# A change to a kernel

A Trainium2 kernel in Tile for eight cores. Each change is traced through the code before it is run; then its result is given, and at the end why.

## The inputs

From the reference program:

~~~python
D_MODEL = 2048
BATCH = 1
SEQ = 512
DEPTH = 1
HEAD_DIM = 128
MIX_W = D_MODEL
RET_HEADS = (MIX_W // 2) // HEAD_DIM
RET_W = RET_HEADS * HEAD_DIM
RET_CHUNK = 128
DSA_HEADS = (MIX_W // 2) // HEAD_DIM
DSA_KV_HEADS = 2
DSA_W = DSA_HEADS * HEAD_DIM
DSA_KV_W = DSA_KV_HEADS * HEAD_DIM
IDX_HEADS = 16
IDX_DIM = 64
TOPK_MAX = 256
Q_BLOCK = 128
D_FF = 4 * D_MODEL
N_MOD = 6
IN_SPLITS = (RET_W, RET_W, RET_W, RET_W,
             DSA_W, DSA_KV_W, DSA_KV_W,
             IDX_HEADS * IDX_DIM, IDX_DIM, IDX_HEADS)
IN_WIDTH = sum(IN_SPLITS)
EPS = 1e-6
kernel_name = "hybrid_retention_dsa_adaln_block"
_drawn_inputs = setup_float32
def setup_float32(seed: int = 0) -> dict:
    key = jax.random.key(0)
    ks = jax.random.split(key, 16)
    nrm = jax.random.normal
    f32 = jnp.float32
    return {
        "x": nrm(ks[0], (BATCH, SEQ, D_MODEL), f32),
        "c": nrm(ks[1], (BATCH, D_MODEL), f32),
        "w_ada": nrm(ks[2], (DEPTH, D_MODEL, N_MOD * D_MODEL), f32) * (0.5 * D_MODEL ** -0.5),
        "b_ada": nrm(ks[3], (DEPTH, N_MOD * D_MODEL), f32) * 0.01,
        "norm1_g": 1.0 + 0.02 * nrm(ks[4], (DEPTH, D_MODEL), f32),
        "norm2_g": 1.0 + 0.02 * nrm(ks[5], (DEPTH, D_MODEL), f32),
        "w_in": nrm(ks[6], (DEPTH, D_MODEL, IN_WIDTH), f32) * (D_MODEL ** -0.5),
        "ret_beta": 1.0 + 0.02 * nrm(ks[7], (DEPTH, RET_W), f32),
        "q_norm_g": 1.0 + 0.02 * nrm(ks[8], (DEPTH, HEAD_DIM), f32),
        "k_norm_g": 1.0 + 0.02 * nrm(ks[9], (DEPTH, HEAD_DIM), f32),
        "idx_k_norm_g": 1.0 + 0.02 * nrm(ks[10], (DEPTH, IDX_DIM), f32),
        "dsa_beta": 1.0 + 0.02 * nrm(ks[11], (DEPTH, DSA_W), f32),
        "w_out": nrm(ks[12], (DEPTH, MIX_W, D_MODEL), f32) * (MIX_W ** -0.5),
        "w_mlp1": nrm(ks[13], (DEPTH, D_MODEL, D_FF), f32) * (D_MODEL ** -0.5),
        "w_mlp2": nrm(ks[14], (DEPTH, D_FF, D_MODEL), f32) * (D_FF ** -0.5),
    }
def setup_float32(seed=0):
    import zlib
    import numpy as np
    out = dict(_drawn_inputs(seed))
    spreads = {}
    factors = {'b_ada': 3.281,
     'norm1_g': 8.0,
     'norm2_g': 21.226,
     'ret_beta': 36.558,
     'q_norm_g': 8.0,
     'k_norm_g': 8.0,
     'idx_k_norm_g': 8.0,
     'dsa_beta': 25.912}
    for name, (base, spread) in spreads.items():
        noise = np.random.default_rng([zlib.crc32(name.encode()), seed]).standard_normal(out[name].shape)
        drawn = base * np.exp(spread * noise) if base else spread * noise
        out[name] = __import__('jax').numpy.asarray(drawn.astype(out[name].dtype))
    for name, factor in factors.items():
        out[name] = (out[name] * factor).astype(out[name].dtype)
    return out
def setup_inputs():
    return {k: jnp.asarray(v).astype(jnp.bfloat16) for k, v in setup_float32(0).items()}
~~~

## The kernel

This version passes the check below. Parts that the changes do not touch are left out, as marked.

~~~python
import numpy as np
import ml_dtypes
from concourse import bass, mybir
BF = mybir.dt.bfloat16
F16 = mybir.dt.float16
F32 = mybir.dt.float32
OP = mybir.AluOpType
AF = mybir.ActivationFunctionType
AX = mybir.AxisListType
ENG = mybir.EngineType
EPS = 1e-6
NEG = -1e30
LOW = -3e38
A8 = ("core_a", "core_b", "hbm")
def input_shard_spec():
    return {
        "w_out": (None, None, A8),
        "w_mlp1": (None, None, A8),
        "w_mlp2": (None, None, A8),
    }
def _tables():
    f4, bf, f2 = np.float32, ml_dtypes.bfloat16, np.float16
# ... lines 23 to 74 left out
def kernel(tc, ins, outs):
# ... lines 76 to 93 left out
    ):
        def T(shape, dt, name, pool_=per):
            return pool_.tile(shape, dt, name=name)
        def acc(name="acc"):
            return psa.tile([128, 512], F32, name=name, tag="acc")
        def scp(name="scp", dt=F32):
            return pss.tile([128, 512], dt, name=name, tag="sc")
        def mps(name="mps", dt=F32):
            return psm.tile([128, 512], dt, name=name, tag="m")
        def view(base, off, shape, dt):
            n = int(np.prod(shape[1:])) * (2 if dt == F32 else 1)
            ap = base[:, off : off + n]
            ap = ap if dt == BF else ap.bitcast(dt)
            if len(shape) == 3:
                ap = ap.rearrange("p (a b) -> p a b", a=shape[1])
            return ap
        arena = T([128, 32768], BF, "arena")
        U = [T([128, 4096], BF, f"U{h}") for h in range(2)]
        wout = T([128, 16, 256], BF, "wout")
        x = [arena[:, 2048 * q : 2048 * (q + 1)].rearrange("p (a d) -> p a d", a=4) for q in range(4)]
        xT = arena[:, 8192:16384].rearrange("p (k t) -> p k t", k=16)
        aoff = [(12288, 8192, 0, 4096), (16384, 20480, 24576, 28672)]
        aAG = [[arena[:, o : o + 4096].rearrange("p (r f) -> p r f", r=8) for o in aoff[h]] for h in range(2)]
        slotAG = [arena[:, 16384 + 2048 * h : 18432 + 2048 * h].rearrange("p (r f) -> p r f", r=8) for h in range(2)]
        slot16 = [slotAG[h].bitcast(F16) for h in range(2)]
        yrAG = [arena[:, 24576 + 2048 * h : 26624 + 2048 * h].rearrange("p (r f) -> p r f", r=8) for h in range(2)]
        ydAG = [arena[:, 28672 + 2048 * h : 30720 + 2048 * h].rearrange("p (r f) -> p r f", r=8) for h in range(2)]
        uAG = [U[h][:].rearrange("p (r f) -> p r f", r=8) for h in range(2)]
        outAG = [[U[h][:, 2048 * t : 2048 * (t + 1)].rearrange("p (r f) -> p r f", r=8) for t in range(2)] for h in range(2)]
# ... lines 123 to 128 left out
        wi1t = [b1.tile([128, 3, 4, 128], BF, name=f"wi1_{q}", offset=3072 * q) for q in range(4)]
        wad = [b1.tile([128, 16, 256], BF, name=f"wad{i}", offset=12288 + 8192 * i) for i in range(2)]
        wi2 = [b2.tile([128, 16, 128], BF, name=f"wi2_{i}", offset=4096 * i) for i in range(4)]
        xg = b2.tile([128, 16, 512], BF, name="xg", offset=16384)
        order = tc.manual_schedule(engines={ENG.SP, ENG.PE, ENG.DVE, ENG.Activation, ENG.Pool})
        with order, tc.collective(
            replica_groups=[list(range(8))],
            shared_outs=[arena[:, 16384:], arena[:, 0:16384], U[0][:], U[1][:], sc1AG[:], sh1AG[:], sh2AG[:]]
            + [t[:] for t in a2aO + ssqAG + [a2aQ]],
            sems=32,
        ) as cc:
            nsem = [0]
            def AG(out, in_, pat="R p f -> S p R f"):
                s = cc.sems[nsem[0]]
                nsem[0] += 1
                inc = cc.remote_dma_broadcast_einops(out, in_, remote_sem=s, repeat=pat)
                cc.wait_inc(s, inc, acquire=[out])
            def A2A(out, in_):
                s = cc.sems[nsem[0]]
                nsem[0] += 1
                inc = cc.remote_dma_broadcast_einops(out, in_, remote_sem=s, rearrange="R p S f -> S p R f")
                cc.wait_inc(s, inc, acquire=[out])
            def after(ins_, dep):
                tc.add_manual_dep(ins_.ins, dep.ins.name, mybir.DependencyInfo(mybir.DependencyClass.Sync, mybir.DependencyReason.DATA))
# ... lines 153 to 163 left out
            D = T([128, 512], F32, "D")
# ... lines 165 to 175 left out
            def load_ada(m, tile):
                return sp(out=tile[:], in_=wada[:, :, bass.ds(pid * 256 + m * 2048, 256)])
            def load_x(q):
                return sp(out=x[q], in_=xin[:, :, 512 * q : 512 * (q + 1)])
            def load_wi1(q):
                ks = slice(4 * q, 4 * q + 4)
                sp(out=wi1t[q][:, 0], in_=win[:, ks, bass.ds(pid * 128 + 5632, 128)])
                sp(out=wi1t[q][:, 1], in_=win[:, ks, bass.ds(soff, 128)])
                sp(out=wi1t[q][:, 2], in_=win[:, ks, bass.ds(pid * 128 + 4096, 128)])
            def load_wi2(i, kh):
                ks = slice(8 * kh, 8 * kh + 8)
                return sp(out=wi2[i][:, ks, :], in_=win[:, ks, bass.ds(pid * 128 + 1024 * i, 128)])
            load_ada(1, wad[0])
# ... lines 189 to 217 left out
            onesA = T([128, 128], F32, "onesA")
            warm = arena[:, 24576:25088]
            dve.memset(warm, 0.0)
            def warmup(n):
                ps = mps("warm")
                for _ in range(n):
                    pe.matmul(ps[:], warm[:, 0:128], warm, start=True, stop=True)
# ... lines 225 to 236 left out
            dve.tensor_tensor(chl[:, :, 1], cs[:], chl[:, :, 0], op=OP.subtract)
            colps = mps("colps", BF)
            pe.transpose(colps[:, 0:16], rowsA[:], idb[0:16, 0:16])
            for j in range(2):
# ... lines 241 to 247 left out
            def ada(m, wt_):
                ps = mps("adaps")
                for j in range(2):
                    for k in range(16):
                        pe.matmul(ps[:, 2 * j : 2 * j + 2], wt_[:, k, 128 * j : 128 * (j + 1)], chl[:, k, :], start=k == 0, stop=k == 15)
                sb = rot.tile([128, 4], F32, name="adasb", tag="adasb")
                dve.tensor_copy(sb[:], ps[:, 0:4])
                for j in range(2):
                    r_ = dve.scalar_tensor_tensor(mods[:, m, j : j + 1], sb[:, 2 * j : 2 * j + 1], cols[:, 16 + 6 * j + m : 17 + 6 * j + m], sb[:, 2 * j + 1 : 2 * j + 2], op0=OP.add, op1=OP.add)
                return r_
            m1 = ada(1, wad[0])
            AG(sc1AG[:], mods[:, 1, :])
            after(load_x(1), m1)
# ... lines 261 to 280 left out
            gpf = T([128, 16], F32, "gpf")
            psG, p_iq, p_sl, p_dq = acc("psG"), acc("p_iq"), acc("p_sl"), acc("p_dq")
            def xt(q):
                for kk in range(4):
                    k = 4 * q + kk
                    ps = scp("xtp", BF)
                    for a in range(4):
                        pe.transpose(ps[:, 128 * a : 128 * (a + 1)], x[q][:, a, 128 * kk : 128 * (kk + 1)], idb)
                    if kk % 2 == 0:
                        dve.tensor_copy(xT[:, k, :], ps[:])
                    else:
                        act.copy(xT[:, k, :], ps[:])
            ssq = T([128, 4], F32, "ssq")
            x2d = arena[:, 0:4096].rearrange("p (q a d) -> p a q d", q=2, a=4)
            def squares(aa):
                for a in aa:
                    junk = view(arena, 20480, [128, 1024], BF).rearrange("p (q d) -> p q d", q=2)
                    act.activation(junk, x2d[:, a], AF.Square, accum_out=ssq[:, a : a + 1])
            def gram(q):
                for k in range(4 * q, 4 * q + 4):
                    for a in range(4):
                        xa = xT[:, k, 128 * a : 128 * (a + 1)]
                        pe.matmul(psG[:, 128 * a : 128 * (a + 1)], xa, xa, start=(k == 8 and a == 0), stop=(k == 15 and a == 3))
            wlo = [view(U[1], 2048 * c, [128, 16, 128], F16) for c in range(2)]
            wd = b1.tile([128, 16, 128], F16, name="wd", offset=28672)
            whp = view(arena, 28672, [128, 32, 128], F16)
            def prep(q):
                for k in range(4 * q, 4 * q + 4):
                    w = wi1t[q]
                    wh = whp[:, 2 * k : 2 * k + 2, :]
                    act.activation(wh, w[:, 0:2, k % 4, :], AF.Copy, scale=gp[:, k : k + 1])
                    for c in (1, 0):
                        dve.scalar_tensor_tensor(wlo[c][:, k, :], w[:, c, k % 4, :], (gp, gpf)[c][:, k : k + 1], wh[:, c, :], op0=OP.mult, op1=OP.subtract)
            def mm_sl(q):
                for k in range(4 * q, 4 * q + 4):
                    pe.matmul(p_sl[:], wlo[1][:, k, :], xT[:, k, :], start=k == 0, stop=k == 15)
            def mm_hi(q):
                for k in range(4 * q, 4 * q + 4):
                    pe.matmul(p_iq[:], whp[:, 2 * k, :], xT[:, k, :], start=k == 0, stop=False)
            def mm_lo(q):
                for k in range(4 * q, 4 * q + 4):
                    pe.matmul(p_iq[:], wlo[0][:, k, :], xT[:, k, :], start=False, stop=False)
            def mk_wd(q):
                for k in range(4 * q, 4 * q + 4):
                    dve.tensor_scalar(wd[:, k, :], wi1t[k // 4][:, 2, k % 4, :], gp[:, k : k + 1], None, op0=OP.mult)
            def mm_dq(q):
                for k in range(4 * q, 4 * q + 4):
                    pe.matmul(p_dq[:], wd[:, k, :], xT[:, k, :], start=k == 0, stop=False)
            def make_xg(q):
                for k in range(4 * q, 4 * q + 4):
                    dve.tensor_scalar(xg[:, k, :], xT[:, k, :], gp[:, k : k + 1], None, op0=OP.mult)
            dg0 = view(arena, 4096, [128, 4, 128], F32)
            dg = T([128, 4, 128], F32, "dg")
            ms = T([128, 4], F32, "ms")
            rms_b, rms2 = (view(U[0], 1024 * i, [128, 512], F32) for i in range(2))
            xt(0)
            dve.scalar_tensor_tensor(gp[:], sc1AG[:].rearrange("p r j -> p (r j)"), 1.0, n1c, op0=OP.add, op1=OP.mult)
            dve.tensor_scalar(gpf[:], gp[:], ff, None, op0=OP.mult)
            sh1 = T([128, 16, 2], BF, "sh1")
            sh1f = sh1AG[:].rearrange("p r j -> p (r j)")
            bias = T([128, 7], F32, "bias")
            rb16 = T([128, 512], BF, "rb16")
            dgb = T([128, 5, 128], BF, "dgb")
            def biases(lo, blocks):
                n = len(blocks)
                ps = mps("biasps")
                for i, w in enumerate(blocks):
                    for k in range(16):
                        pe.matmul(ps[:, 2 * i : 2 * i + 2], w(k), sh1[:, k, :], start=k == 0, stop=k == 15)
                sb = rot.tile([128, 8], F32, name="biassb", tag="biassb")
                dve.tensor_copy(sb[:, 0 : 2 * n], ps[:, 0 : 2 * n])
                sv = sb[:, 0 : 2 * n].rearrange("p (i two) -> p i two", two=2)
                dve.tensor_tensor(bias[:, lo : lo + n], sv[:, :, 0], sv[:, :, 1], op=OP.add)
            def w1col(c):
                return lambda k: wi1t[k // 4][:, c, k % 4, :]
            prep(0)
            warmup(8)
            xt(1)
            warmup(2)
            mm_sl(0)
            prep(1)
            mm_hi(0)
            squares((0, 1))
            make_xg(0)
            m0 = ada(0, wad[1])
            AG(sh1AG[:], mods[:, 0, :])
            make_xg(1)
            mm_sl(1)
            xt(2)
            squares((2, 3))
            mm_lo(0)
            gram(2)
            prep(2)
            act.activation(onesA[:], ones32[:], AF.Copy, scale=A1)
            act.activation(idA2[:], id32[:], AF.Copy, scale=A2)
            mm_hi(1)
            xt(3)
            mm_sl(2)
            gram(3)
            dve.tensor_copy(sh1[:, :, 0], sh1f)
            dve.tensor_tensor(sh1[:, :, 1], sh1f, sh1[:, :, 0], op=OP.subtract)
            rmsps = mps("rmsps")
            for a in range(4):
                dve.scalar_tensor_tensor(dg0[:, a, :], psG[:, 128 * a : 128 * (a + 1)], ssq[:, a : a + 1], id32[:], op0=OP.add, op1=OP.mult)
            prep(3)
            biases(0, [w1col(c) for c in range(3)])
            dve.tensor_tensor(bias[:, 1:2], bias[:, 1:2], f1, op=OP.mult)
            for h in range(2):
                sl_ = slice(256 * h, 256 * (h + 1))
                pe.matmul(rmsps[:, sl_], ones32[:], dg0[:, 2 * h : 2 * h + 2, :].rearrange("p a d -> p (a d)"), start=True, stop=True)
                act.activation(rms_b[:, sl_], rmsps[:, sl_], AF.Ln, scale=1.0 / 2048, bias=epsc[:])
                act.activation(rms_b[:, sl_], rms_b[:, sl_], AF.Exp, scale=0.5)
                dve.tensor_scalar(rms2[:, sl_], rmsps[:, sl_], 1.0 / 2048, EPS, op0=OP.mult, op1=OP.add)
            mm_lo(1)
            mm_sl(3)
            pss_ = [scp("msq_s0"), scp("msq_s1")]
            p_qk = [None, None]
            def gen_qk():
                for i in range(2):
                    p_qk[i] = acc(f"p_qk{i}")
                    for k in range(16):
                        pe.matmul(p_qk[i][:], wi2[i][:, k, :], xg[:, k, :], start=k == 0, stop=False)
                        yield
            g_qk = gen_qk()
            def fill(g, n):
                for _ in range(n):
                    if next(g, "end") == "end":
                        return
            slot_in = [view(arena, 256 * h, [128, 256], F16) for h in range(2)]
            a2aI = [view(U[0], 2048 + 768 * h, [128, 8, 48], F32) for h in range(2)]
            a2aQI = view(U[0], 3584, [128, 8, 32], F32)
            def own(ap):
                return ap.rearrange("p (b s j) -> p b s j", b=2, s=8)
            def tmp(name, bufs=2):
                return rot.tile([128, 256], F32, name=name, tag=name, bufs=bufs)
            class H:
                pass
            P = [H(), H()]
            def half(h):
                return slice(256 * h, 256 * (h + 1))
            def slot1a(h):
                o = P[h]
                o.vs = tmp("vs")
                dve.scalar_tensor_tensor(o.vs[:], rms_b[:, half(h)], bias[:, 1:2], p_sl[:, half(h)], op0=OP.mult, op1=OP.add)
                o.sq = tmp("sq")
                act.activation(o.sq[:], o.vs[:], AF.Square)
            def slot1c(h):
                pe.matmul(pss_[h][:, 0:256], idA2[:], rms2[:, half(h)], start=True, stop=False)
            def slot1b(h):
                pe.matmul(pss_[h][:, 0:256], onesA[:], P[h].sq[:], start=False, stop=True)
            def rs_of(ps):
                m2 = tmp("m2")
                act.activation(m2[:], ps[:, 0:256], AF.Ln)
                act.activation(m2[:], m2[:], AF.Exp, scale=-0.5)
                return m2
            def slot2(h):
                o = P[h]
                m2 = rs_of(pss_[h])
                sv = tmp("sv", 1)
                dve.scalar_tensor_tensor(sv[:], o.vs[:], sgn, m2[:], op0=OP.mult, op1=OP.mult)
                hi = rot.tile([128, 256], F16, name="hi", tag="hi", bufs=1)
                dve.tensor_copy(hi[:], sv[:])
                r_ = dve.scalar_tensor_tensor(slot_in[h], hi[:], f6, sv[:], op0=OP.mult, op1=OP.add)
                AG(slotAG[h], slot_in[h].bitcast(BF))
                return r_
            def add_bias(pp, c, i):
                dve.tensor_scalar(dg[:, i, :], id32[:], bias[:, c : c + 1], None, op0=OP.mult)
                pe.matmul(pp[:], dg[:, i, :], rms_b, start=False, stop=True)
            def add_bias16(pp, c, i):
                dve.tensor_scalar(dgb[:, i, :], idb, bias[:, c : c + 1], None, op0=OP.mult)
                pe.matmul(pp[:], dgb[:, i, :], rb16[:], start=False, stop=True)
            def dq1(h):
                o = P[h]
                sq = tmp("sq")
                act.activation(sq[:], p_dq[:, half(h)], AF.Square)
                o.psd = mps("msq_d")
                pe.matmul(o.psd[:, 0:256], idE[:], rms2[:, half(h)], start=True, stop=False)
                pe.matmul(o.psd[:, 0:256], onesD[:], sq[:], start=False, stop=True)
            def slot_copy(h):
                k16 = a2aI[h].bitcast(F16)
                act.copy(k16[:, :, 64:96].rearrange("p s (b j) -> p b s j", b=2), own(slot_in[h]))
            def iq_out(h):
                iv = a2aI[h][:, :, 0:32].rearrange("p s (b j) -> p b s j", b=2)
                r_ = act.copy(iv, own(p_iq[:, half(h)]))
                A2A(a2aO[h][:], a2aI[h])
                return r_
            def q_out(h):
                m2 = rs_of(P[h].psd)
                k16 = a2aQI.bitcast(F16)
                qv = k16[:, :, 32 * h : 32 * h + 32].rearrange("p s (b j) -> p b s j", b=2)
                for b in range(2):
                    ts = slice(256 * h + 128 * b, 256 * h + 128 * (b + 1))
                    r_ = dve.scalar_tensor_tensor(
                        qv[:, b], p_dq[:, ts].rearrange("p (s j) -> p s j", s=8), gqk[:], own(m2[:])[:, b], op0=OP.mult, op1=OP.mult)
                return r_
# ... lines 476 to 510 left out
            def throttled(d, n=2):
                if len(bulk) >= n:
                    after(d, bulk[-n])
                bulk.append(d)
            def load_ada2(m, t_):
                for kh in range(2):
                    throttled(sp(out=t_[:, 8 * kh : 8 * kh + 8, :], in_=wada[:, 8 * kh : 8 * kh + 8, bass.ds(pid * 256 + m * 2048, 256)]))
# ... lines 518 to 527 left out
            def load_w1(i):
                w1h[i] = b1.tile([128, 16, 512], BF, name=f"w1_{i}", offset=16384 * i)
                for kh in range(4):
                    throttled(sp(out=w1h[i][:, 4 * kh : 4 * kh + 4, :], in_=w1in[:, 4 * kh : 4 * kh + 4, 512 * i : 512 * (i + 1)]))
            def w1(k, f):
                return w1h[f // 4][:, k, 128 * (f % 4) : 128 * (f % 4 + 1)]
            ik = view(U[1], 0, [128, 512], F32)
            vg = [view(U[1], 1024 + 512 * g, [128, 4, 128], F16) for g in range(2)]
            iqq = [view(U[1], 2048 + 512 * h, [128, 256], F32).rearrange("p (b r j) -> p b r j", b=2, r=8) for h in range(2)]
            qq = [view(U[1], 3072 + 256 * h, [128, 256], F16).rearrange("p (b r j) -> p b r j", b=2, r=8) for h in range(2)]
            orig = [view(arena, 20480 + 512 * h, [128, 256], F32) for h in range(2)]
            wk = [view(arena, 21504 + 512 * h, [128, 256], F32) for h in range(2)]
            L = [view(arena, 22528 + 256 * h, [128, 128], F32) for h in range(2)]
            Z = [view(arena, 23040 + 256 * h, [128, 128], F32) for h in range(2)]
            pool.memset(orig[1][:, 192:256], LOW)
            def ik1(h):
                o = P[h]
                o.psk = mps("psk")
                for i, r in enumerate((4, 5, 6)):
                    pe.matmul(o.psk[:, 0:256], selik, slot16[h][:, r, :], start=i == 0, stop=i == 2)
                o.sq = tmp("sq")
                act.activation(o.sq[:], o.psk[:, 0:256], AF.Square)
            def ik2(h):
                o = P[h]
                ps = mps("ikms")
                pe.matmul(ps[:, 0:256], blk, o.sq[:], start=True, stop=True)
                o.rs = tmp("m2")
                act.activation(o.rs[:], ps[:, 0:256], AF.Ln, bias=epsc[:])
                act.activation(o.rs[:], o.rs[:], AF.Exp, scale=-0.5)
            def ik3(h):
                dve.scalar_tensor_tensor(ik[:, half(h)], P[h].psk[:, 0:256], idxg, P[h].rs[:], op0=OP.mult, op1=OP.mult)
            def hw1(h):
                iv = a2aO[h][:, :, 0:32].rearrange("p r (b j) -> p b r j", b=2)
                act.copy(iqq[h], iv)
                a16 = a2aO[h][:].bitcast(F16)
                psw = scp("psw")
                for e in range(2):
                    for i, r in enumerate((4, 5, 6)):
                        pe.matmul(psw[:, 32 * e : 32 * e + 32], aselh[e], a16[:, r, 64:96], start=i == 0, stop=i == 2)
                P[h].psw = psw
            def qq_copy():
                a16 = a2aQ[:].bitcast(F16)
                for h in range(2):
                    act.copy(qq[h], a16[:, :, 32 * h : 32 * h + 32].rearrange("p r (b j) -> p b r j", b=2))
            def hw2(h):
                dve.tensor_tensor(S32[h][:, :, 0:16], P[h].psw[:, 0:64].rearrange("p (a j) -> p a j", a=4), mask16.unsqueeze(1).to_broadcast([128, 4, 16]), op=OP.mult)
            def scores(b, name):
                h, bb, nk = b // 2, b % 2, 128 * (b + 1)
                r_ = []
                for e in range(2):
                    pr = slice(64 * e, 64 * e + 64)
                    psc = scp("psc")
                    pe.matmul(psc[:, 0:nk], iqq[h][pr, bb].rearrange("p r j -> p (r j)"), ik[pr, 0:nk], start=True, stop=True)
                    r = tmp("vs") if b == 1 else b2.tile([128, 512], F32, name=f"r{name}{e}", offset=4096 * (b % 2) + 2048 * e)
                    act.activation(r[:, 0:nk], psc[:, 0:nk], AF.Relu)
                    r_.append(r)
                return r_
            def wsum(b, r_, pscore, g0):
                h, bb = b // 2, b % 2
                w = 64 * (b + 1)
                for hf in range(2):
                    po = pscore[32 * (g0 + hf) : 32 * (g0 + hf) + 32, 0:w]
                    for e in range(2):
                        pe.matmul(po, S32[h][:, 2 * e + bb, :], r_[e][:, w * hf : w * (hf + 1)], start=e == 0, stop=(e == 1 and hf == 0))
                    if hf == 1:
                        pe.matmul(po[:, w - 128 : w], sel16, cbt[:], start=False, stop=True)
            def gen_sort(h):
                G, W = ((64, 128), (128, 256))[h]
                for r in range(16):
                    src = orig[h] if r == 0 else wk[h]
                    dve.max(L[h][0:G, 8 * r : 8 * r + 8], src[0:G, 0:W])
                    if r < 15:
# ... lines 600 to 606 left out
                dve.tensor_reduce(thr[0:G, :], Z[h][0:G, :], axis=AX.X, op=OP.min)
                dve.tensor_scalar(mb[h][0:G, 0:W], orig[h][0:G, 0:W], thr[0:G, :], NEG, op0=OP.is_lt, op1=OP.mult)
                yield
            ydin = [T([128, 8, 2, 16], BF, f"ydin{h}") for h in range(2)]
            def vtrans(h):
                for g in range(2):
                    ps = mps("vtp", F16)
                    for c in range(2):
                        pe.transpose(ps[:, 128 * c : 128 * (c + 1)], slot16[h][:, 2 + g, 128 * c : 128 * (c + 1)], id16)
                    act.copy(vg[g][:, 2 * h : 2 * h + 2, :], ps[:, 0:256].rearrange("p (c d) -> p c d", c=2))
            def gen_dsa(b):
                h, bb, nk = b // 2, b % 2, 128 * (b + 1)
                psl = scp("psl")
                for g in range(2):
                    q = qq[h][:, bb, 4 * g : 4 * g + 4, :].rearrange("p r j -> p (r j)")
                    for hh in range(h + 1):
                        lo, hi = 256 * hh, min(nk, 256 * (hh + 1))
                        pe.matmul(psl[64 * g : 64 * g + 64, lo:hi], q, slot16[hh][:, g, 0 : hi - lo], start=hh == 0, stop=False)
                if b == 0:
                    pe.matmul(psl[:, 0:128], rep[0], cbt[:], start=False, stop=True)
                else:
                    w = nk // 2
                    g0 = 2 if b == 3 else 0
                    for hf in range(2):
                        pe.matmul(psl[:, w * hf : w * (hf + 1)], rep[g0 + hf], mb[h][:, 0:w], start=False, stop=hf == 1)
                nmx = rot.tile([128, 1], F32, name="nmx", tag="nmx")
                dve.tensor_reduce(nmx[:], psl[:, 0:nk], axis=AX.X, op=OP.max, negate=True)
                p = view(arena, 23552 + 512 * (b % 2), [128, 512], F16)
                sm = rot.tile([128, 1], F32, name="sm", tag="sm")
                act.activation(p[:, 0:nk], psl[:, 0:nk], AF.Exp, bias=nmx[:], accum_out=sm[:])
                yield
                rs = rot.tile([128, 1], F32, name="rs", tag="rs")
                dve.reciprocal(rs[:], sm[:])
                dve.tensor_scalar(p[:, 0:nk], p[:, 0:nk], rs[:], None, op0=OP.mult)
                pst = mps("pst", F16)
                for c in range(b + 1):
                    pe.transpose(pst[:, 128 * c : 128 * (c + 1)], p[:, 128 * c : 128 * (c + 1)], id16)
                pT = rot.tile([128, 512], F16, name="pT", tag="pT")
                act.copy(pT[:, 0:nk], pst[:, 0:nk])
                yield
                pso = mps("pso")
                for g in range(2):
                    for c in range(b + 1):
                        pe.matmul(pso[:, 64 * g : 64 * g + 64], vg[g][:, c, :], pT[:, 128 * c + 64 * g : 128 * c + 64 * g + 64], start=c == 0, stop=c == b)
                dve.tensor_tensor(ydin[h][:, :, bb, :], pso[:, 0:128].rearrange("p (h j) -> p h j", h=8), dsab.unsqueeze(2).to_broadcast([128, 8, 16]), op=OP.mult)
                yield
            rot_qk = [view(arena, 3072 + 512 * i, [128, 512], BF) for i in range(2)]
            rv16 = [view(arena, 1024 + 512 * i, [128, 512], BF) for i in range(2)]
            def rotate1(i):
                pp = p_qk[i]
                add_bias16(pp, 3 + i, 1 + i)
                act.copy(rv16[i], pp[:])
            swb = [view(arena, 6656 + 512 * i, [128, 512], BF) for i in range(2)]
            def rotate2(i):
                ps = mps("swp")
                pe.matmul(ps[:], swapm, rv16[i], start=True, stop=True)
                act.copy(swb[i], ps[:])
            def rotate3(i):
                dve.tensor_tensor(rv16[i], rv16[i], cos, op=OP.mult)
                dve.tensor_tensor(swb[i], swb[i], sin, op=OP.mult)
                dve.tensor_tensor(rot_qk[i], rv16[i], swb[i], op=OP.add)
            rv = view(arena, 4096, [128, 4, 128], F16)
            sg = view(arena, 4608, [128, 4, 128], F32)
            sge = view(arena, 5632, [128, 512], F32)
            rstdc = T([128, 4], F32, "rstdc")
            def bias_vg():
                for i in range(2):
                    dve.tensor_scalar(dgb[:, 3 + i, :], idb, bias[:, 5 + i : 6 + i], None, op0=OP.mult)
            pvg = [None] * 4
            def gen_vg():
                for a in range(4):
                    pvg[a] = acc(f"pvg{a}")
                    for k in range(16):
                        for i in range(2):
                            pe.matmul(pvg[a][:, 128 * i : 128 * (i + 1)], xg[:, k, 128 * a : 128 * (a + 1)], wi2[2 + i][:, k, :], start=(k == 0 and i == 0), stop=False)
                        if k % 2 == 1:
                            yield
                    pe.matmul(pvg[a][:, 0:256], rb16[:, 128 * a : 128 * (a + 1)], dgb[:, 3:5, :].rearrange("p a d -> p (a d)"), start=False, stop=True)
            def vg_out(a):
                act.activation(rv[:, a, :], pvg[a][:, 0:128], AF.Copy, scale=rstdc[:, a : a + 1])
                act.activation(sg[:, a, :], pvg[a][:, 128:256], AF.Copy, scale=rstdc[:, a : a + 1])
            def gate(h):
                lo = 256 * h
                sgf = sg.rearrange("p a d -> p (a d)")[:, lo : lo + 256]
                e_ = sge[:, lo : lo + 256]
                dve.tensor_scalar(e_, sgf, -80.0, None, op0=OP.max)
                act.activation(e_, e_, AF.Exp, scale=-1.0)
                act.activation(e_, e_, AF.Ln, bias=1.0)
                act.activation(e_, e_, AF.Exp, scale=-1.0)
                dve.tensor_tensor(sgf, sgf, e_, op=OP.mult)
            sS = [view(arena, 6656 + (0, 512, 896, 1152)[i], [128, 512 - 128 * i], BF) for i in range(4)]
            def ret_scores(i):
                N = 512 - 128 * i
                ps = scp("psS")
                pe.matmul(ps[:, 0:N], rot_qk[1][:, 128 * i : 128 * (i + 1)], rot_qk[0][:, 128 * i : 512], start=True, stop=True)
                dve.scalar_tensor_tensor(sS[i], ps[:, 0:N], rstdc[:, i : i + 1], D[:, 0:N], op0=OP.mult, op1=OP.mult)
            yrin = [T([128, 256], BF, f"yrin{h}") for h in range(2)]
            def gen_ret(j):
                pso = mps("pso_r")
                for i in range(j + 1):
                    pe.matmul(pso[:, 0:128], sS[i][:, 128 * (j - i) : 128 * (j - i + 1)], rv[:, i, :], start=i == 0, stop=i == j)
                st = rot.tile([128, 6], F32, name="st", tag="st")
                mv = rot.tile([128, 2], F32, name="mv", tag="mv")
                dve.bn_stats(st[:], pso[:, 0:128])
                dve.bn_aggr(mv[:], st[:])
                lr = rot.tile([128, 1], F32, name="lr", tag="lr")
                act.activation(lr[:], mv[:, 1:2], AF.Ln, bias=mse[:, j : j + 1])
                act.activation(lr[:], lr[:], AF.Exp, scale=-0.5)
                sgr = rot.tile([128, 128], F32, name="sgr", tag="sgr")
                act.activation(sgr[:], sg[:, j, :], AF.Copy, scale=lr[:])
                yield
                y = rot.tile([128, 128], BF, name="y", tag="y")
                dve.scalar_tensor_tensor(y[:], pso[:, 0:128], mv[:, 0:1], sgr[:], op0=OP.subtract, op1=OP.mult)
                pst = scp("pst_r", BF)
                pe.transpose(pst[:, 0:128], y[:], idb)
                act.activation(yrin[j // 2][:, 128 * (j % 2) : 128 * (j % 2 + 1)], pst[:, 0:128], AF.Copy, scale=retb)
                if j % 2 == 1:
                    AG(yrAG[j // 2], yrin[j // 2][:])
                yield
            mse = T([128, 4], F32, "mse")
            ik1(0)
            mm_dq(0)
            ik2(0)
            mm_dq(1)
            ik3(0)
            hw1(0)
            hw2(0)
            ik1(1)
            psA = acc("pscoreA")
            r1 = scores(1, "a")
            mm_dq(2)
            ik2(1)
            wsum(1, r1, psA, 0)
            act.copy(orig[0][0:64, 0:128], psA[0:64, 0:128])
            g_sA = gen_sort(0)
            hw1(1)
            mm_dq(3)
            add_bias16(p_dq, 2, 0)
            wad2 = arena[:, 8192:12288].rearrange("p (k c) -> p k c", k=16)
            wsc2 = b1.tile([128, 16, 256], BF, name="wsc2", offset=16384)
            wsh2 = b1.tile([128, 16, 256], BF, name="wsh2", offset=24576)
            load_ada2(2, wad2)
            wo_in = ins["w_out"][0].rearrange("(k p) c -> p k c", p=128)
            for kh in range(2):
                throttled(sp(out=wout[:, 8 * kh : 8 * kh + 8, :], in_=wo_in[:, 8 * kh : 8 * kh + 8, :]))
            w1in = ins["w_mlp1"][0].rearrange("(k p) c -> p k c", p=128)
            w2in = ins["w_mlp2"][0].rearrange("(k p) c -> p k c", p=128)
            load_ada2(4, wsc2)
            load_ada2(3, wsh2)
            load_w1(0)
            dq1(0)
            dq1(1)
            fill(g_sA, 1)
            ik3(1)
            hw2(1)
            fill(g_sA, 5)
            q_out(0)
            q_out(1)
            A2A(a2aQ[:], a2aQI)
            dve.tensor_reduce(ms[:], dg0, axis=AX.X, op=OP.add)
            dve.tensor_scalar(ms[:], ms[:], 1.0 / 2048, EPS, op0=OP.mult, op1=OP.add)
            dve.tensor_scalar(mse[:], ms[:], EPS, None, op0=OP.mult)
            act.activation(rstdc[:], ms[:], AF.Ln)
            act.activation(rstdc[:], rstdc[:], AF.Exp, scale=-0.5)
            fill(g_qk, 99)
            fill(g_sA, 5)
            biases(3, [lambda k, i=i: wi2[i][:, k, :] for i in range(2)])
            vtrans(0)
            qq_copy()
            fill(g_sA, 1)
            rotate1(0)
            rotate1(1)
            d0 = gen_dsa(0)
            fill(d0, 1)
            biases(5, [lambda k, i=i: wi2[i][:, k, :] for i in (2, 3)])
            rotate2(0)
            rotate2(1)
            bias_vg()
            g_vg = gen_vg()
            fill(g_vg, 4)
            fill(g_sA, 1)
            fill(d0, 1)
            fill(g_vg, 4)
            rotate3(0)
            fill(g_sA, 1)
            fill(d0, 1)
            fill(g_vg, 1)
            vg_out(0)
            fill(g_sA, 1)
            rotate3(1)
            fill(g_vg, 9)
            ada(2, wad2)
            vg_out(1)
            fill(g_sA, 99)
            d1 = gen_dsa(1)
            fill(d1, 1)
            vtrans(1)
            gate(0)
            ret_scores(0)
            ada(4, wsc2)
            fill(d1, 1)
            ret_scores(1)
            fill(g_vg, 2)
            fill(d1, 1)
            AG(ydAG[0], ydin[0][:].rearrange("p h b j -> p (h b j)"))
            rr = [gen_ret(j) for j in range(4)]
            fill(rr[0], 1)
            fill(rr[1], 1)
            wg2 = arena[:, 8192:12288].rearrange("p (k c) -> p k c", k=16)
            load_ada2(5, wg2)
            fill(g_vg, 6)
            fill(rr[0], 1)
            fill(rr[1], 1)
            r2 = scores(2, "b")
            ada(3, wsh2)
            AG(sh2AG[:], mods[:, 3, :])
            psB = acc("pscoreB")
            load_w1(1)
            wsum(2, r2, psB, 0)
            act.copy(orig[1][0:64, 0:192], psB[0:64, 0:192])
            gate1 = mods[:, 2, :]
            g2s = T([128, 2], F32, "g2s")
            dve.scalar_tensor_tensor(g2s[:], mods[:, 4, :], 1.0, colC[:, 12:14], op0=OP.add, op1=OP.mult)
            g_sB = gen_sort(1)
            w2c = [None] * 4
            def load_w2():
                for i in range(4):
                    w2c[i] = b2.tile([128, 16, 256], BF, name=f"w2_{i}", offset=8192 * i)
                    for kh in range(2):
                        throttled(sp(out=w2c[i][:, 8 * kh : 8 * kh + 8, :], in_=w2in[:, 16 * i + 8 * kh : 16 * i + 8 * kh + 8, :]))
            def w2(k):
                return w2c[k // 16][:, k % 16, :]
            x1 = T([128, 2, 512], BF, "x1")
            rstd2 = [T([128, 2], F32, f"rstd2{h}") for h in range(2)]
            rms2b = [T([128, 256], F32, f"rms2b{h}") for h in range(2)]
            pm = [None, None]
            def wout_part(h, first, last_, rhs, k0):
                if first:
                    pm[h] = acc("pm")
                for j in range(2):
                    for k in range(8):
                        pe.matmul(pm[h][:, 256 * j : 256 * (j + 1)], wout[:, k0 + k, 128 * j : 128 * (j + 1)], rhs[:, k], start=(first and j == 0 and k == 0), stop=(last_ and j == 1 and k == 7))
            def wout_a(h):
                wout_part(h, h == 1, h == 0, yrAG[h], 0)
            def wout_b(h):
                wout_part(h, h == 0, h == 1, ydAG[h].rearrange("p c (h b j) -> p h b c j", h=8, b=2), 8)
            def resid(h):
                hs = half(h)
                u = rot.tile([128, 2, 256], BF, name="u", tag="vs")
                sq = rot.tile([128, 2, 256], BF, name="sqx", tag="sq")
                for j in range(2):
                    dve.scalar_tensor_tensor(x1[:, j, hs], pm[h][:, 256 * j : 256 * (j + 1)], gate1[:, j : j + 1], xo[:, j, hs], op0=OP.mult, op1=OP.add)
                    act.activation(sq[:, j, :], x1[:, j, hs], AF.Square)
                    dve.tensor_scalar(u[:, j, :], x1[:, j, hs], g2s[:, j : j + 1], None, op0=OP.mult)
                AG(uAG[h], u[:].rearrange("p j t -> p (j t)"))
                ps = mps("ssqp")
                for t in range(2):
                    for j in range(2):
                        pe.matmul(ps[:, t : t + 1], sq[:, j, 128 * t : 128 * (t + 1)], onesb[:], start=j == 0, stop=j == 1)
                si = T([128, 2], F32, f"ssqi{h}")
                dve.tensor_copy(si[:], ps[:, 0:2])
                AG(ssqAG[h][:], si[:])
            def norm_x1(h):
                m = T([128, 2], F32, f"m{h}")
                dve.tensor_reduce(m[:], ssqAG[h][:].rearrange("p r t -> p t r"), axis=AX.X, op=OP.add)
                dve.tensor_scalar(m[:], m[:], 1.0 / 2048, EPS, op0=OP.mult, op1=OP.add)
                dve.reciprocal(rstd2[h][:], m[:])
                ln = T([128, 2], F32, f"ln{h}")
                act.activation(ln[:], m[:], AF.Ln)
                act.activation(ln[:], ln[:], AF.Exp, scale=0.5)
                ps = mps("rms2p")
                for t in range(2):
                    dve.tensor_scalar(dg[:, 2 * h + t, :], id32[:], ln[:, t : t + 1], None, op0=OP.mult)
                    pe.matmul(ps[:, 128 * t : 128 * (t + 1)], ones32[:], dg[:, 2 * h + t, :], start=True, stop=True)
                act.copy(rms2b[h][:], ps[:, 0:256])
            x1t = T([128, 4, 256], BF, "x1t")
            def x1_tok(h):
                for t in range(2 * h, 2 * h + 2):
                    ps = scp("x1tp", BF)
                    for j in range(2):
                        pe.transpose(ps[:, 128 * j : 128 * (j + 1)], x1[:, j, 128 * t : 128 * (t + 1)], idb)
                    act.copy(x1t[:, t, :], ps[:, 0:256])
            b2c = T([128, 8], F32, "b2c")
            def mlp1(h, f, ain):
                pz = acc("pz")
                for k in range(16):
                    pe.matmul(pz[:, 0:256], w1(k, f), uAG[h][:, k // 2, 256 * (k % 2) : 256 * (k % 2 + 1)], start=k == 0, stop=k == 15)
                zz = rot.tile([128, 256], F32, name="zz", tag="m2")
                dve.scalar_tensor_tensor(zz[:], rms2b[h][:], b2c[:, f : f + 1], pz[:, 0:256], op0=OP.mult, op1=OP.add)
                dve.scalar_tensor_tensor(ain[:, f % 2, :], zz[:], 0.0, zz[:], op0=OP.max, op1=OP.mult)
            def mlp1_half(h, hook=None):
                for c in range(4):
                    ain = rot.tile([128, 2, 256], BF, name="ain", tag="ain", bufs=3)
                    for i in range(2):
                        mlp1(h, 2 * c + i, ain)
                        if hook:
                            hook(2 * c + i)
                    AG(aAG[h][c], ain[:].rearrange("p i t -> p (i t)"))
            g2b = T([128, 256], F32, "g2b")
            def gen_mlp2(h, t):
                py = acc("py")
                for c in range(4):
                    for r in range(8):
                        for i in range(2):
                            pe.matmul(py[:, 0:256], aAG[h][c][:, r, 256 * i + 128 * t : 256 * i + 128 * (t + 1)], w2(8 * r + 2 * c + i), start=(c, r, i) == (0, 0, 0), stop=(c, r, i) == (3, 7, 1))
                        if r % 4 == 3:
                            yield
                o1 = rot.tile([128, 256], F32, name="o1", tag="m2")
                dve.scalar_tensor_tensor(o1[:], py[:, 0:256], rstd2[h][:, t : t + 1], g2b[:], op0=OP.mult, op1=OP.mult)
                ob = rot.tile([128, 256], BF, name="ob", tag="ob")
                dve.tensor_tensor(ob[:], o1[:], x1t[:, 2 * h + t, :], op=OP.add)
                AG(outAG[h][t], ob[:])
                r0 = 256 * h + 128 * t
                nc.sync.dma_start(out=outs[0][0, r0 : r0 + 128, :].rearrange("p (r f) -> p r f", r=8), in_=outAG[h][t])
            wout_b(0)
            wout_a(0)
            resid(0)
            r3 = scores(3, "c")
            ada(5, wg2)
            sh2 = T([128, 16], BF, "sh2")
            dve.tensor_copy(sh2[:], sh2AG[:].rearrange("p r j -> p (r j)"))
            wsum(3, r3, psB, 2)
            act.copy(orig[1][64:128, :], psB[64:128, 0:256])
            psb2 = mps("psb2")
            for f in range(8):
                for k in range(16):
                    pe.matmul(psb2[:, f : f + 1], w1(k, f), sh2[:, k : k + 1], start=k == 0, stop=k == 15)
            dve.tensor_copy(b2c[:], psb2[:, 0:8])
            fill(g_vg, 99)
            vg_out(2)
            vg_out(3)
            load_w2()
            fill(g_sB, 1)
            for i in range(2, 4):
                ret_scores(i)
            gate(1)
            fill(g_sB, 1)
            fill(rr[2], 1)
            fill(rr[3], 1)
            fill(rr[2], 1)
            fill(rr[3], 1)
            x1_tok(0)
            psg = mps("psg")
            for i in range(2):
                dve.tensor_scalar(dg[:, i, :], id32[:], mods[:, 5, i : i + 1], None, op0=OP.mult)
                pe.matmul(psg[:, 128 * i : 128 * (i + 1)], ones32[:], dg[:, i, :], start=True, stop=True)
            act.copy(g2b[:], psg[:, 0:256])
            fill(g_sB, 1)
            norm_x1(0)
            def hook(f):
                fill(g_sB, 2)
                if f == 2:
                    wout_a(1)
            mlp1_half(0, hook)
            g20 = gen_mlp2(0, 0)
            fill(g_sB, 99)
            d2, d3 = gen_dsa(2), gen_dsa(3)
            fill(d2, 1)
            fill(d3, 1)
            fill(g20, 2)
            fill(d2, 1)
            fill(d3, 1)
            fill(g20, 2)
            fill(d2, 1)
            fill(d3, 1)
            AG(ydAG[1], ydin[1][:].rearrange("p h b j -> p (h b j)"))
            fill(g20, 99)
            wout_b(1)
            resid(1)
            g21 = gen_mlp2(0, 1)
            fill(g21, 5)
            x1_tok(1)
            norm_x1(1)
            fill(g21, 99)
            mlp1_half(1)
            for t in range(2):
                fill(gen_mlp2(1, t), 99)
~~~

## The check

Each version is built for the chip and then run in the instruction-level simulator with its race detector on. The run must end, and the outputs must be finite and agree with the reference within bounds. A version can fail by a data race, a semaphore race, a deadlock, NaN or inf, wrong values, a read of memory that it has not written, or a refusal by the build. The simulator fills memory that was never written with NaN and refuses most reads of bytes that still belong to an earlier tile. Tile gives a tile its slot at its first write; tiles of one tag take their slots in the order in which the code first writes them, while other ready work may be reordered; a deadlock over slots is found when the kernel is built. The race detector takes semaphore waits and drains, with what follows from them, as order. Queue order serves between TensorE's matmuls and transposes, except in the row-tile case below; on another engine it does not order a compute instruction's write after an earlier compute instruction's read, whatever the distance. It also counts as data races, when nothing orders them, two engines on one PSUM bank and 32-partition quadrant, reads included; two matmuls from different row tiles of one tiling mode into one bank and quadrant; and two Pool instructions in which different Q7 cores both read or both write the same 16 partitions, the cores being counted from each operand's start partition. A wait on an engine's compute instruction covers its earlier compute instructions. Most reads of SBUF or PSUM bytes last written under another tensor's name are refused, padding included.

## Change 1, to the kernel above

~~~diff
--- before.py
+++ after.py
@@ -360,21 +360,21 @@
             mm_sl(0)
             prep(1)
             mm_hi(0)
-            squares((0, 1))
+            squares((0, 1, 2))
             make_xg(0)
             m0 = ada(0, wad[1])
             AG(sh1AG[:], mods[:, 0, :])
             make_xg(1)
             mm_sl(1)
             xt(2)
-            squares((2, 3))
             mm_lo(0)
             gram(2)
             prep(2)
+            squares((3,))
             act.activation(onesA[:], ones32[:], AF.Copy, scale=A1)
             act.activation(idA2[:], id32[:], AF.Copy, scale=A2)
+            xt(3)
             mm_hi(1)
-            xt(3)
             mm_sl(2)
             gram(3)
             dve.tensor_copy(sh1[:, :, 0], sh1f)
@@ -388,11 +388,13 @@
             for h in range(2):
                 sl_ = slice(256 * h, 256 * (h + 1))
                 pe.matmul(rmsps[:, sl_], ones32[:], dg0[:, 2 * h : 2 * h + 2, :].rearrange("p a d -> p (a d)"), start=True, stop=True)
+            for h in range(2):
+                sl_ = slice(256 * h, 256 * (h + 1))
                 act.activation(rms_b[:, sl_], rmsps[:, sl_], AF.Ln, scale=1.0 / 2048, bias=epsc[:])
                 act.activation(rms_b[:, sl_], rms_b[:, sl_], AF.Exp, scale=0.5)
                 dve.tensor_scalar(rms2[:, sl_], rmsps[:, sl_], 1.0 / 2048, EPS, op0=OP.mult, op1=OP.add)
+            mm_sl(3)
             mm_lo(1)
-            mm_sl(3)
             pss_ = [scp("msq_s0"), scp("msq_s1")]
             p_qk = [None, None]
             def gen_qk():
@@ -753,7 +755,6 @@
             w2in = ins["w_mlp2"][0].rearrange("(k p) c -> p k c", p=128)
             load_ada2(4, wsc2)
             load_ada2(3, wsh2)
-            load_w1(0)
             dq1(0)
             dq1(1)
             fill(g_sA, 1)
@@ -769,61 +770,54 @@
             act.activation(rstdc[:], ms[:], AF.Ln)
             act.activation(rstdc[:], rstdc[:], AF.Exp, scale=-0.5)
             fill(g_qk, 99)
-            fill(g_sA, 5)
+            fill(g_sA, 99)
             biases(3, [lambda k, i=i: wi2[i][:, k, :] for i in range(2)])
             vtrans(0)
             qq_copy()
-            fill(g_sA, 1)
             rotate1(0)
             rotate1(1)
-            d0 = gen_dsa(0)
+            d0, d1 = gen_dsa(0), gen_dsa(1)
             fill(d0, 1)
+            fill(d1, 1)
             biases(5, [lambda k, i=i: wi2[i][:, k, :] for i in (2, 3)])
             rotate2(0)
             rotate2(1)
+            ada(2, wad2)
+            wg2 = arena[:, 8192:12288].rearrange("p (k c) -> p k c", k=16)
+            load_ada2(5, wg2)
+            load_w1(0)
             bias_vg()
             g_vg = gen_vg()
-            fill(g_vg, 4)
-            fill(g_sA, 1)
+            fill(g_vg, 3)
             fill(d0, 1)
-            fill(g_vg, 4)
-            rotate3(0)
-            fill(g_sA, 1)
-            fill(d0, 1)
-            fill(g_vg, 1)
-            vg_out(0)
-            fill(g_sA, 1)
-            rotate3(1)
-            fill(g_vg, 9)
-            ada(2, wad2)
-            vg_out(1)
-            fill(g_sA, 99)
-            d1 = gen_dsa(1)
             fill(d1, 1)
             vtrans(1)
-            gate(0)
-            ret_scores(0)
-            ada(4, wsc2)
-            fill(d1, 1)
-            ret_scores(1)
-            fill(g_vg, 2)
+            fill(g_vg, 6)
+            rotate3(0)
+            rotate3(1)
+            vg_out(0)
+            fill(d0, 1)
             fill(d1, 1)
             AG(ydAG[0], ydin[0][:].rearrange("p h b j -> p (h b j)"))
+            fill(g_vg, 9)
+            vg_out(1)
+            ret_scores(0)
+            ret_scores(1)
+            gate(0)
             rr = [gen_ret(j) for j in range(4)]
+            r2 = scores(2, "b")
+            ada(4, wsc2)
             fill(rr[0], 1)
             fill(rr[1], 1)
-            wg2 = arena[:, 8192:12288].rearrange("p (k c) -> p k c", k=16)
-            load_ada2(5, wg2)
-            fill(g_vg, 6)
+            psB = acc("pscoreB")
+            wsum(2, r2, psB, 0)
+            act.copy(orig[1][0:64, 0:192], psB[0:64, 0:192])
             fill(rr[0], 1)
             fill(rr[1], 1)
-            r2 = scores(2, "b")
             ada(3, wsh2)
             AG(sh2AG[:], mods[:, 3, :])
-            psB = acc("pscoreB")
             load_w1(1)
-            wsum(2, r2, psB, 0)
-            act.copy(orig[1][0:64, 0:192], psB[0:64, 0:192])
+            ada(5, wg2)
             gate1 = mods[:, 2, :]
             g2s = T([128, 2], F32, "g2s")
             dve.scalar_tensor_tensor(g2s[:], mods[:, 4, :], 1.0, colC[:, 12:14], op0=OP.add, op1=OP.mult)
@@ -919,32 +913,20 @@
                 r0 = 256 * h + 128 * t
                 nc.sync.dma_start(out=outs[0][0, r0 : r0 + 128, :].rearrange("p (r f) -> p r f", r=8), in_=outAG[h][t])
             wout_b(0)
+            r3 = scores(3, "c")
+            wsum(3, r3, psB, 2)
+            act.copy(orig[1][64:128, :], psB[64:128, 0:256])
             wout_a(0)
             resid(0)
-            r3 = scores(3, "c")
-            ada(5, wg2)
             sh2 = T([128, 16], BF, "sh2")
             dve.tensor_copy(sh2[:], sh2AG[:].rearrange("p r j -> p (r j)"))
-            wsum(3, r3, psB, 2)
-            act.copy(orig[1][64:128, :], psB[64:128, 0:256])
-            psb2 = mps("psb2")
-            for f in range(8):
-                for k in range(16):
-                    pe.matmul(psb2[:, f : f + 1], w1(k, f), sh2[:, k : k + 1], start=k == 0, stop=k == 15)
-            dve.tensor_copy(b2c[:], psb2[:, 0:8])
-            fill(g_vg, 99)
-            vg_out(2)
-            vg_out(3)
-            load_w2()
-            fill(g_sB, 1)
-            for i in range(2, 4):
-                ret_scores(i)
-            gate(1)
-            fill(g_sB, 1)
-            fill(rr[2], 1)
-            fill(rr[3], 1)
-            fill(rr[2], 1)
-            fill(rr[3], 1)
+            def b2_half(lo):
+                ps = mps("psb2")
+                for f in range(4):
+                    for k in range(16):
+                        pe.matmul(ps[:, f : f + 1], w1(k, lo + f), sh2[:, k : k + 1], start=k == 0, stop=k == 15)
+                dve.tensor_copy(b2c[:, lo : lo + 4], ps[:, 0:4])
+            b2_half(0)
             x1_tok(0)
             psg = mps("psg")
             for i in range(2):
@@ -952,15 +934,40 @@
                 pe.matmul(psg[:, 128 * i : 128 * (i + 1)], ones32[:], dg[:, i, :], start=True, stop=True)
             act.copy(g2b[:], psg[:, 0:256])
             fill(g_sB, 1)
+            fill(g_vg, 4)
+            fill(g_sB, 1)
             norm_x1(0)
+            d2, d3 = gen_dsa(2), gen_dsa(3)
             def hook(f):
-                fill(g_sB, 2)
-                if f == 2:
+                if f == 0:
+                    b2_half(4)
+                    fill(g_vg, 5)
+                    vg_out(2)
+                    fill(g_sB, 2)
+                elif f == 1:
+                    fill(g_vg, 99)
+                    vg_out(3)
+                    gate(1)
+                    for i in range(2, 4):
+                        ret_scores(i)
+                    fill(g_sB, 2)
+                elif f == 2:
+                    load_w2()
+                    fill(rr[2], 1)
+                    fill(rr[3], 1)
+                    fill(g_sB, 2)
+                elif f == 3:
+                    fill(rr[2], 1)
+                    fill(rr[3], 1)
+                    fill(g_sB, 2)
+                elif f == 4:
                     wout_a(1)
+                    fill(g_sB, 2)
+                else:
+                    fill(g_sB, 3)
             mlp1_half(0, hook)
             g20 = gen_mlp2(0, 0)
             fill(g_sB, 99)
-            d2, d3 = gen_dsa(2), gen_dsa(3)
             fill(d2, 1)
             fill(d3, 1)
             fill(g20, 2)
~~~

### Trace

1. Hunks in order, no judgement.
 - Front end: `squares` becomes (0,1,2) early and (3,) after `prep(2)`, touching `ssq`, the arena junk at 20480 and x at 0:4096. `xt(3)` goes before `mm_hi(1)`, using tag "sc".
 - `rmsps`: both matmuls come first, then Ln/Exp/tensor_scalar per half. `mm_sl(3)` goes before `mm_lo(1)`.
 - `load_w1(0)` moves later; `ada(2)` and the `wg2` load move earlier; `g_sA` is drained early.
 - d0 and d1 run interleaved; `g_vg` is split 3+6+9; `r2`, psB, `ada(4)` and `ada(5)` move.
 - `scores(3)` and its wsum go before `wout_a(0)`; `b2c` is made in two halves.
 - The rest of `g_vg`, `gate(1)`, `ret_scores(2,3)`, rr[2], rr[3] and `load_w2` go into `hook`, where `wout_a(1)` moves from f == 2 to f == 4.

2. Does each `ssq` column exist before use? x2d spans arena 0:4096, which is x[0] and x[1], both loaded for `xt(0)` and `xt(1)`. Columns 0,1,2 and then 3 are written before `dg0` reads `ssq[:, a : a + 1]`. Gram starts at `k == 8`, so it covers only q=2,3. dg0 overlays x[2] at 4096:5120, and the last reader of x[2] is `xt(2)`, still earlier. Closed.

3. Can `xt(3)` stall PE? Its transposes need the "sc" copies on DVE and ACT. Those sit behind `prep(2)`, `squares((3,))` and two constant copies, none waiting on a later PE instruction. `mm_sl(3)` still ends p_sl at k=15, and `mm_lo(1)` writes only p_iq. Closed.

4. rmsps: the second `start=True` clears bits over the bank, not data, so half 0 survives, as the Trainium skill's PSUM page says. The new neighbour is DVE reading half 0 beside ACT's Ln of half 1, in one bank. The simulator counts two readers on one bank as a race, and previously a PE write stood between them. Tile serialises any same-bank pair of two engines within one tensor, reads included, so the tile's tracker orders Ln(1) and the DVE read. rms_b and rms2 halves are disjoint. Closed by that rule.

5. Loads. `wg2` reuses arena 8192:12288 and is traced after `ada(2, wad2)`, so the DMA waits for those matmuls. w1_0 takes b1 bytes 0:16384 over wi1t and wad[0], whose readers (`biases(0)`, `mk_wd`, `ada(0)`, `ada(1)`) are past. w1_1 takes 16384:32768 over wsc2 and wsh2; `load_w1(1)` follows both `ada(4)` and `ada(3)`. Each throttle edge points at bulk[-2], an earlier load. `ada(5)` follows its load. No cycle.

6. Early d1. Stage 1 needs mb[0], written by the last part of `gen_sort(0)`; `fill(g_sA, 99)` now precedes it (its middle lines are left out, unchanged). p is at 23552 for b=0 and 24064 for b=1, 512 each, disjoint. sm and pT live across yields in pairs; d2 and d3 already held the same pair under the same tags, so the slot count serves. Stage 3 of d1 reads vg c=0,1, made by `vtrans(0)`. Both parts of ydin[0] are written before `AG(ydAG[0]...)`. Closed.

7. `g_vg` by count: eight yields per a, with the bias matmul of a issued on resumption after 8(a+1). 3+6=9 finishes pvg0 before `vg_out(0)`; 18 finishes pvg1 (at 17). Then 4 gives 22 and 5 gives 27, past 25, so pvg2 is complete at `vg_out(2)`. 99 ends pvg3 before `vg_out(3)`. `gate(0)` follows outputs 0 and 1, and `gate(1)` follows 2 and 3. Both rotate3 calls read swb at 6656:7680 before `ret_scores(0)` writes sS there. Closed.

8. Do "acc" slots lock? The four opening accumulators imply at least four. First-write order is now pvg0, pvg1, pvg2, psB, pm, pz, pvg3, pz. When psB comes, pvg0 and pvg1 are read out. When pm comes, pvg2 and psB are live. When pvg3 comes, psB and pm(0) have been read by `act.copy` and `resid(0)`. Even under strict rotation pvg3 would wait for `vg_out(2)`, which depends only on PE work already issued. From f=4, pm(1), one pz and later py make three. Closed.

9. Do "m" slots lock? gen_ret holds pso_r across a yield, and two calls hold two. Between the halves of rr[0] and rr[1] stand only psB, wsum and a copy; `ada(4)` is before and `ada(3)` after. Between hook(2) and hook(3) stand the printed sort steps and mlp1(3), which uses "acc" and a rot tile. `b2_half(4)` is in hook(0). No "m" tile is asked for in either gap. Closed.

10. b2 overlays. r2 takes bytes 0:4096 and r3 4096:8192, over wi2[0] and wi2[1], whose last readers are g_qk and `biases(3)`. w2 covers everything including wi2[2], wi2[3] and xg; `load_w2()` at f=2 follows `fill(g_vg, 99)` at f=1. Its first reader is gen_mlp2, afterwards. Closed.

11. Late retention against incoming aAG. After f=1, aAG[0][0] lands at 12288:16384, only old xT. After f=3, 8192:12288, wg2, already read by `ada(5)`. After f=5, 0:4096, where rot_qk was last read at f=1. After f=7, 4096:8192, holding rv, sg, sS, last read at f=2 by rr. Each local reader is traced before this core's own gather into those bytes; for the peers' writes after f=5 and f=7 it also counts that each peer has by then waited for `yrAG[1]`. `yrAG[1]` is sent in hook(3) and read by `wout_a(1)` at f=4. Closed.

12. `b2c`: columns 0..3 come from `b2_half(0)`, columns 4..7 from hook(0), while mlp1 first reads column 4 at f=4. w1(k, 4..7) is in w1h[1], loaded. orig[1] is whole before the first `fill(g_sB, 1)`; `fill(g_sB, 99)` precedes d2. pm(1) starts in `wout_a(1)`, its flag at j=0,k=0, and ends in `wout_b(1)`. The gather count is unchanged, so the 32 semaphores suffice.

13. Weighing: no fault found. The riskiest new access is the late use of arena 4096:8192 inside the MLP, closed by the order of aoff[0], which puts 4096 last, after `wout_a(1)` at f=4 has waited for `yrAG[1]`. Next is the rmsps read pair, closed by same-bank serialisation. The remainder of doubt is in the left-out slot counts and the collective's ready signals. Forecast: passes.

Verdict before the run: it passes the check (chance of passing: 85 in 100).

### Result

The version passed the check.

## Why change 1 passed

A near version deadlocked:

~~~text
concourse.bass_interp.DeadlockException: Deadlock detected!
Tile adaps_1257 (needed by I-1258, InstMatmult from kernel.py::252) is waiting for a slot of tag 'm' of pool 'psm' (bufs=2); all of that tag's slots are held by pso_r_1234, pso_r_1245.
Tile w1_1_1352 (needed by I-1353, InstDMACopy from kernel.py::533) is waiting for a slot of tag 'offset=16384 bytes=16384 bufs=1 align_bytes=32' of pool 'b1' (bufs=1); live tiles on the bytes of that tag's free slots: wsc2_826, wsh2_827.
If the tiles on a line above must be live at the same time, raise bufs= for their tag or give some of them another tag.
[cut]
~~~

From that version to this one:

~~~diff
--- before.py
+++ after.py
@@ -807,7 +807,7 @@
             rr = [gen_ret(j) for j in range(4)]
             r2 = scores(2, "b")
+            ada(4, wsc2)
             fill(rr[0], 1)
             fill(rr[1], 1)
-            ada(4, wsc2)
             psB = acc("pscoreB")
             wsum(2, r2, psB, 0)
~~~

The easiest place to break was the two slots of tag `m` in pool `psm`. Each `gen_ret` call takes `pso_r` with `mps("pso_r")` before its yield and still reads it after the yield, in `dve.scalar_tensor_tensor(y[:], pso[:, 0:128], ...)`. So `fill(rr[0], 1)` followed by `fill(rr[1], 1)` holds both slots until the second pair of fills.

The near version had `ada(4, wsc2)` between those pairs. Its `ps = mps("adaps")` needs a third slot, and the slots' releases depend on reads that the code writes only later, which `tc.manual_schedule` keeps behind `ada(4, wsc2)` in the engines' order. The message says so: `adaps_1257` waits for tag 'm' (bufs=2), held by `pso_r_1234` and `pso_r_1245`. Its second line follows: `w1_1` needs the bytes of `wsc2_826` and `wsh2_827`, whose last readers are that stuck `ada(4, wsc2)` and the later `ada(3, wsh2)`.

Here `ada(4, wsc2)` stands before the first fill. Between the pairs only `psB = acc("pscoreB")`, `wsum` and an `act.copy` remain, and none asks for an `m` tile. For rr[2] and rr[3] the gap lies between `f == 2` and `f == 3` of `hook`. There the printed code runs sort steps and `mlp1`, whose PSUM tile is `acc("pz")`.

On a chip. No chip run of this version is shown, and a pass in the simulator leaves that open.

The trace in hindsight. The forecast was right, and step 9 decided it: two `pso_r` held, `ada(4)` before and `ada(3)` after. The near version's message confirms the two slots, which the printed lines leave out.

Step 8 is false in "The four opening accumulators imply at least four". A tile takes its slot at its first write, and in the printed code `psG` is read into `dg0` before `mm_dq(0)` first writes `p_dq`, so these four are not all live at once. The pass settles that the slots of tag `acc` suffice.

Step 1 is loose in putting "The rest of `g_vg`" into `hook`: `fill(g_vg, 4)` stands before `norm_x1(0)`, as step 7 counts it.

Step 5 is false in "(`biases(0)`, `mk_wd`, `ada(0)`, `ada(1)`)" as the list of readers: `prep` also reads `wi1t`, earlier still, and `ada(0, wad[1])` reads `wad[1]`, which `w1_0` does not overlap. The conclusion stands.

Steps 6 and 13 rest partly on left-out slot counts; the pass settles that the build finds no deadlock.

To carry over. When a change moves calls around generators that keep a PSUM tile across a yield, list every tile of the same tag requested between that tile's first write and its last read, and compare the total held with the tag's `bufs`.
